# A change to a kernel

A Trainium2 kernel in Tile for eight cores. Each change is traced through the code before it is run; then its result is given, and at the end why.

## The inputs

From the reference program:

~~~python
D_MODEL = 1024
BATCH = 1
SEQ = 256
DEPTH = 2
GRID_W = 64
CTX_LEN = 256
N_MOD = 9
D_FF = 2816
N_BRANCH = 4
BRANCH_WIDTH = D_MODEL // 2
GLA_HEADS = 4
GLA_DV = BRANCH_WIDTH // GLA_HEADS
GLA_DK = GLA_DV // 2
GLA_RANK = 16
GLA_NORMALIZER = 16.0
GLA_CHUNK = 64
SGU_GROUPS = 4
SGU_GC = BRANCH_WIDTH // SGU_GROUPS
SGU_CHUNK = 128
FNET_GROUPS = 4
FNET_GC = BRANCH_WIDTH // FNET_GROUPS
CONV_TAPS = 3
EPS = 1e-6
IN_SIZES = (GLA_HEADS * GLA_DK, GLA_HEADS * GLA_DK, BRANCH_WIDTH, BRANCH_WIDTH, 2 * GLA_RANK,
            BRANCH_WIDTH, BRANCH_WIDTH, BRANCH_WIDTH, BRANCH_WIDTH, BRANCH_WIDTH, BRANCH_WIDTH)
COL_Q = GLA_HEADS * GLA_DK
COL_K = 2 * GLA_HEADS * GLA_DK
COL_V = COL_K + BRANCH_WIDTH
COL_R = COL_V + BRANCH_WIDTH
COL_A = COL_R + 2 * GLA_RANK
IN_WIDTH = COL_A + 6 * BRANCH_WIDTH
kernel_name = 'hybrid_gla_sgu_fnet_conv_dit_block'
_drawn_inputs = setup_float32
def setup_float32(seed: int = 0) -> dict:
    key = jax.random.key(0)
    ks = jax.random.split(key, 22)
    def nrm(k, shape, scale):
        return scale * jax.random.normal(k, shape, jnp.float32)
    return {
        'x': nrm(ks[0], (BATCH, SEQ, D_MODEL), 1.0),
        'c': nrm(ks[1], (BATCH, D_MODEL), 1.0),
        'ctx': nrm(ks[2], (BATCH, CTX_LEN, D_MODEL), 1.0),
        'c_ctx': nrm(ks[3], (D_MODEL,), 1.0),
        'w_ada': nrm(ks[4], (DEPTH, D_MODEL, N_MOD * D_MODEL), 0.5 * D_MODEL ** -0.5),
        'b_ada': nrm(ks[5], (DEPTH, N_MOD * D_MODEL), 0.02),
        'g_norm': 1.0 + nrm(ks[6], (DEPTH, 3, D_MODEL), 0.05),
        'w_ff1': nrm(ks[7], (DEPTH, 2, D_MODEL, D_FF), D_MODEL ** -0.5),
        'w_ff3': nrm(ks[8], (DEPTH, 2, D_MODEL, D_FF), D_MODEL ** -0.5),
        'w_ff2': nrm(ks[9], (DEPTH, 2, D_FF, D_MODEL), D_FF ** -0.5),
        'w_in': nrm(ks[10], (DEPTH, D_MODEL, IN_WIDTH), D_MODEL ** -0.5),
        'w_gla_a2': nrm(ks[11], (DEPTH, 2, GLA_RANK, GLA_HEADS * GLA_DK), GLA_RANK ** -0.5),
        'b_gla_a2': 2.0 + nrm(ks[12], (DEPTH, 2, GLA_HEADS * GLA_DK), 0.1),
        'g_gla_norm': 1.0 + nrm(ks[13], (DEPTH, GLA_HEADS, GLA_DV), 0.05),
        'w_sgu': nrm(ks[14], (DEPTH, SGU_GROUPS, SGU_CHUNK, SGU_CHUNK), 0.5 * SGU_CHUNK ** -0.5),
        'b_sgu': 1.0 + nrm(ks[15], (DEPTH, SGU_GROUPS, SGU_CHUNK), 0.1),
        'w_conv': nrm(ks[16], (DEPTH, CONV_TAPS, BRANCH_WIDTH), CONV_TAPS ** -0.5),
        'w_branch': nrm(ks[17], (DEPTH, N_BRANCH, BRANCH_WIDTH, D_MODEL), BRANCH_WIDTH ** -0.5),
        'w_gate': nrm(ks[18], (DEPTH, N_BRANCH, D_MODEL, D_MODEL), D_MODEL ** -0.5),
        'b_gate': nrm(ks[19], (DEPTH, N_BRANCH, D_MODEL), 0.02),
        'w_out': nrm(ks[20], (DEPTH, D_MODEL, D_MODEL), D_MODEL ** -0.5),
        'g_final': 1.0 + nrm(ks[21], (D_MODEL,), 0.05),
    }
def setup_float32(seed=0):
    import zlib
    import numpy as np
    out = dict(_drawn_inputs(seed))
    spreads = {}
    factors = {'b_gla_a2': 53.184, 'g_gla_norm': 7.203, 'b_gate': 8.0, 'w_gla_a2': 8.0, 'b_sgu': 2.702}
    for name, (base, spread) in spreads.items():
        noise = np.random.default_rng([zlib.crc32(name.encode()), seed]).standard_normal(out[name].shape)
        drawn = base * np.exp(spread * noise) if base else spread * noise
        out[name] = jnp.asarray(drawn.astype(out[name].dtype))
    for name, factor in factors.items():
        out[name] = (out[name] * factor).astype(out[name].dtype)
    return out
def setup_inputs():
    return {k: jnp.asarray(v).astype(jnp.bfloat16) for k, v in setup_float32(0).items()}
~~~

## The kernel

This version passes the check below. Parts that the changes do not touch are left out, as marked.

~~~python
import numpy as np
import ml_dtypes
import concourse.bass as bass
from concourse import mybir
BF = mybir.dt.bfloat16
F32 = mybir.dt.float32
ACT = mybir.ActivationFunctionType
ALU = mybir.AluOpType
# ... lines 9 to 15 stand in the diff
        "x": (None, eight, None),
        "ctx": (None, eight, None),
        "w_ff1": (None, None, None, eight),
        "w_ff3": (None, None, None, eight),
        "w_ff2": (None, None, eight, None),
    }
def _constants():
    P = 128
    t = np.arange(P)
    S, T = t[:, None], t[None, :]
    mf, mb, masks_f, masks_b = [], [], [], []
    for h in LEVELS:
# ... lines 28 to 30 left out
        mf.append(np.where(query, (S >= mid) & (S <= T), (S > T) & (S < mid)))
        mb.append(np.where(~query, (S >= T) & (S < mid), (S >= mid) & (S < T)))
        same = (S // (2 * h)) == (T // (2 * h))
        masks_f.append(same & (S < mid) & (T >= mid))
        masks_b.append(same & (S >= mid) & (T < mid))
    mf.append(S <= T)
    mb.append(S >= T)
# ... lines 38 to 41 left out
    cs = np.concatenate([np.cos(ang), np.sin(ang)], axis=1)
    parts = dict(
        ident=eye,
# ... lines 45 to 50 left out
        mf=np.concatenate(mf, axis=1),
        mb=np.concatenate(mb, axis=1),
        masks=np.concatenate(masks, axis=1),
    )
    offs, cols, o = {}, [], 0
    for k, v in parts.items():
# ... lines 57 to 59 left out
        cols.append(v)
    table = np.concatenate(cols, axis=1).astype(ml_dtypes.bfloat16)
    cl = []
    for half in range(2):
# ... lines 64 to 67 left out
        for f, sg in ((np.cos, 1.0), (np.sin, -1.0)):
            for src in (own, other):
                blocks.append(sg * sc * f(2 * np.pi * np.outer(src, own) / 256))
        cl.append(np.concatenate(blocks, axis=1))
# ... lines 72 to 83 left out
def kernel(tc, ins, outs):
    nc = tc.nc
    V, A, PE, SP, PO = nc.vector, nc.scalar, nc.tensor, nc.sync, nc.gpsimd
    offs, table, cl_np, vec_np = _constants()
    tab_d = nc.inline_tensor(table, name="k_tab")
    cl_d = nc.inline_tensor(cl_np, name="k_cl")
    vec_d = nc.inline_tensor(vec_np, name="k_vec")
    from contextlib import ExitStack
    es = ExitStack()
    with es:
        cpool = es.enter_context(tc.sbuf_pool(name="const", bufs=1))
        wpool = es.enter_context(tc.sbuf_pool(name="wts", bufs=1))
# ... lines 96 to 102 stand in the diff
            with tc.collective(replica_groups=GROUPS, shared_outs=[dst], sems=1, stream=stream) as cc:
                (recv,) = cc.sems
                inc = cc.remote_dma_broadcast_einops(dst, src, remote_sem=recv, repeat="R p f -> S p R f")
                cc.wait_inc(recv, inc, acquire=[dst])
        def alltoall(dst, src, stream):
            with tc.collective(replica_groups=GROUPS, shared_outs=[dst], sems=1, stream=stream) as cc:
                (recv,) = cc.sems
                inc = cc.remote_dma_broadcast_einops(dst, src, remote_sem=recv, rearrange="R p S f -> S p R f")
                cc.wait_inc(recv, inc, acquire=[dst])
        A.preload_act_table_set("natural_log_exp_and_others")
        pid = SP.partition_id()
# ... lines 114 to 121 left out
        def wload(out, in_, n, free=False):
            kk = out.shape[1]
            step = (kk + n - 1) // n
            for i in range(0, kk, step):
# ... lines 126 to 130 left out
                        reason="dma pacing",
                    )
                flow.append(ins_)
        tab = cpool.tile([128, table.shape[1]], BF, name="tab")
        early = offs["cs"][0]
        A.dma_start(out=tab[:, :early], in_=tab_d[:, :early])
        def C(k):
            a, b = offs[k]
            return tab[:, a:b]
        crow = cpool.tile([16, 128], BF, name="crow")
        SP.dma_start(out=crow[0:8, :], in_=ins["c"][0, :].rearrange("(k p) -> k p", p=128))
# ... lines 142 to 148 stand in the diff
        wada[0, 0] = wpool.tile([128, 8, 256], BF, name="wada00", tag="wada0")
        SP.dma_start(
            out=wada[0, 0][:],
            in_=ins["w_ada"][0, :, bass.ds(pid * 256, 256)].rearrange("(k p) c -> p k c", p=128),
        )
        vra = cpool.tile([128, 128], BF, name="vra")
        A.dma_start(out=vra[0:72, :], in_=ins["b_ada"][0].rearrange("(r p) -> r p", p=128))
        A.dma_start(out=vra[72:120, :], in_=ins["g_norm"].rearrange("l n (k p) -> (l n k) p", p=128))
        vrb = cpool.tile([128, 128], BF, name="vrb")
        A.dma_start(out=vrb[0:72, :], in_=ins["b_ada"][1].rearrange("(r p) -> r p", p=128))
        A.dma_start(out=vrb[72:80, :], in_=ins["g_final"].rearrange("(k p) -> k p", p=128))
        ffw = {}
        def load_ffn(l, j):
            a = wpool.tile([128, 8, 352], BF, name="w1", tag="w1", bufs=2)
            b = wpool.tile([128, 8, 352], BF, name="w3", tag="w3", bufs=2)
            c = wpool.tile([128, 3, 1024], BF, name="w2", tag="w2", bufs=2)
# ... lines 165 to 175 left out
        vec = cpool.tile([128, 6], F32, name="vec")
        SP.dma_start(out=vec[:], in_=vec_d[bass.ds(half, 1)].rearrange("o p c -> (o p) c"))
        cl = cpool.tile([128, 4, 128], BF, name="cl")
# ... lines 179 to 192 left out
        def load_mixer(l):
# ... lines 194 to 206 left out
            d["wa2"] = cpool.tile([128, 128], BF, name=f"wa2_{l}")
            PO.memset(d["wa2"][:], 0.0)
            d["ba2"] = cpool.tile([1, 2, 64], BF, name=f"ba2_{l}")
# ... lines 210 to 216 left out
            d["ws"] = cpool.tile([128, 128], BF, name=f"ws_{l}")
            SP.dma_start(out=d["ws"][:], in_=ins["w_sgu"][l, bass.ds(grp, 1)].rearrange("o i j -> (o i) j"))
            d["bs"] = cpool.tile([1, 128], BF, name=f"bs_{l}")
# ... lines 220 to 236 left out
        for s in range(2):
            pt = ps([128, 8, 32], BF)
            for k in range(8):
                PE.transpose(pt[:, k, :], xrow[s][:, k * 128 : (k + 1) * 128], C("ident")[0:32, 0:32])
            t = cpool.tile([128, 8, 32], F32, name=f"sT{s}")
            V.tensor_copy(t[:], pt[:])
            sT.append(t)
        epsc = cpool.tile([128, 1], F32, name="epsc")
        V.memset(epsc[:], EPS)
        def sig_into(o, x, scale=-1.0, bias=0.0):
            A.activation(o, x, ACT.Exp, scale=scale, bias=bias)
            A.activation(o, o, ACT.Ln, bias=1.0)
            A.activation(o, o, ACT.Exp, scale=-1.0)
        def rsqrt(y, x):
            A.activation(y, x, ACT.Ln, bias=epsc[:])
            A.activation(y, y, ACT.Exp, scale=-0.5)
        pt = ps([128, 16], BF)
# ... lines 254 to 270 stand in the diff
            t = cpool.tile([128, rows], F32, name=nm)
            V.tensor_copy(t[:], p[:, 0:rows])
            return t
# ... lines 274 to 300 stand in the diff
                bias.unsqueeze(2).to_broadcast([128, 8 * ntile, 2]), ALU.add,
            )
            mods[l, part] = m
        def mod_scale(l, n, sc):
            a = cpool.tile([128, 8, 2], F32, name=f"A{l}{n}")
            V.scalar_tensor_tensor(
                a[:], sc, 1.0, hold["gnorm"][:, l, n, :].unsqueeze(2).to_broadcast([128, 8, 2]), ALU.add, ALU.mult
            )
            return a
        def mod_first(l):
            m = mods[l, 0]
            mod[l, 0] = [mod_scale(l, 0, m[:, 8:16, :]), m[:, 0:8, :], None]
        def mod_rest(l):
            m = mods[l, 1]
            g0 = cpool.tile([128, 8, 2], F32, name=f"G{l}0")
            V.tensor_scalar(g0[:], m[:, 0:8, :], 0.5, None, ALU.mult)
            mod[l, 0][2] = g0
            mod[l, 1] = [mod_scale(l, 1, m[:, 16:24, :]), m[:, 8:16, :], m[:, 24:32, :]]
            g2 = cpool.tile([128, 8, 2], F32, name=f"G{l}2")
            V.tensor_scalar(g2[:], m[:, 48:56, :], 0.5, None, ALU.mult)
# ... lines 321 to 324 left out
        def spawn(prio, gen, at=0.0):
            tasks.append([prio, len(tasks), gen, at, None])
        def run():
            now = 0.0
            while tasks:
                def ready(t):
                    if t[4] is not None:
# ... lines 332 to 334 left out
                cand = [(r, t) for r, t in cand if r is not None]
# ... lines 336 to 356 left out
        clock = [0.0]
        def signal(ev, lat=0.0):
            events[ev] = clock[0] + lat
        U = 0.12
        def rms(s):
            sq = apool.tile([128, 8, 32], BF, name="sq", tag=f"sq{s}")
            A.activation(sq[:], sT[s][:], ACT.Square)
            pm = ps([128, 32])
            for k in range(8):
                PE.matmul(pm[:], C("onesd"), sq[:, k, :], start=(k == 0), stop=(k == 7))
# ... lines 367 to 393 stand in the diff
                    dt = 2 * b + d
                    for k in range(nk):
                        PE.matmul(p[:, d, :], lhs(k, dt), mov(k), start=(k == 0), stop=(k == nk - 1))
                for d in range(2):
                    dt = 2 * b + d
                    o = snd[:, :, dt, :]
                    i = p[:, d, :].rearrange("p (s t) -> p s t", t=32)
                    g = G[:, dt, s : s + 1]
                    if d == 0:
                        V.tensor_scalar(o, i, g, None, ALU.mult)
                    else:
                        A.activation(o, i, ACT.Copy, scale=g)
                if b < 3:
                    yield (2 * nk * U, 0)
            if done:
                signal(done)
            rcv = xpool.tile([128, 8, 8, 32], BF, name="yrcv", tag=f"rcv{s}", bufs=2)
            alltoall(rcv[:].rearrange("p r d t -> p r (d t)"), snd[:].rearrange("p r d t -> p r (d t)"), s)
            yield (2 * nk * U, 3.6)
            p = ps([128, 8, 32])
            for r in range(8):
                PE.matmul(p[:], C("ident"), rcv[:, r], start=(r == 0), stop=(r == 7))
            V.tensor_tensor(sT[s][:], sT[s][:], p[:], ALU.add)
            yield (8 * U, 1.1)
        def t_ffn(s, l, j, n, done=None):
            w1, w3, w2 = ffw[l, j]
            gT = apool.tile([128, 3, 256], BF, name="gT", tag=f"gT{s}")
            sp = ((0, 128), (128, 128), (256, 96))
            sas = []
            for m, (m0, mw) in enumerate(sp):
                pa = ps([128, 256])
                proj(pa[0:mw], lambda k: w1[:, k, m0 : m0 + mw], s)
                sa = apool.tile([128, 256], F32, name="sa", tag="sa", bufs=4)
                sig_into(sa[0:mw], pa[0:mw])
                V.tensor_tensor(sa[0:mw], sa[0:mw], pa[0:mw], ALU.mult)
                sas.append(sa)
                yield (8 * U, 0)
            for m, (m0, mw) in enumerate(sp):
                pb = ps([128, 256])
                proj(pb[0:mw], lambda k: w3[:, k, m0 : m0 + mw], s)
# ... lines 434 to 439 stand in the diff
                lambda k: gT[0 : kw[k], k, :], done,
            )
        def transp(dst, src, rows=128):
            PE.transpose(dst, src, C("ident")[0:rows, 0:rows])
        def t_gla_prep(s, l, natural, g):
            d = mxw[l]
            pa = ps([128, 256])
            o = pa[:].rearrange("p (r t) -> p r t", t=32)
            for k in range(8):
                q = k % 4
                PE.matmul(
                    o[32 * q : 32 * q + 32], d["wa"][:, k, :], hT[s][:, :, k, :],
                    start=(k < 4), stop=(k >= 4), skip_group_check=True,
                )
            if natural:
# ... lines 455 to 468 stand in the diff
                V.tensor_copy(kT[64:128, 0, :], pqk[64:128, order[0]])
                V.tensor_scalar(qT[0:64, :], pqk[0:64, order[0]], 0.125, None, ALU.mult)
                V.tensor_scalar(qT[64:128, :], pqk[0:64, order[0]], 0.125, None, ALU.mult)
            yield (8 * U, 0)
            pl = ps([128, 2, 128])
            for o in range(2):
                PE.matmul(pl[:, o, :], aT[:, o, :], d["wa2"][:], start=True, stop=False)
# ... lines 476 to 489 stand in the diff
            V.tensor_tensor(gl[:].rearrange("p o r c -> p (o r c)"), gg[:], ghf, ALU.subtract)
# ... lines 491 to 501 stand in the diff
                        for r, nm in enumerate(("mf", "mb")):
                            mv = C(nm)[:, b * 512 : (b + 1) * 512]
                            PE.matmul(
                                pe[64 * r : 64 * r + 64, :], src[:, 0, r, :], mv, start=st, stop=not st,
                                skip_group_check=True,
                            )
                    A.activation(
                        E[:, 4 * b : 4 * b + 4, :].rearrange("p l t -> p (l t)"), pe[:], ACT.Exp, scale=1.0 / 16
                    )
                g["E"] = E
            pk = ps([128, 2, 2, 64])
            for r, mk in enumerate(("mkf", "mkb")):
                PE.matmul(pk[:, :, r, :], C(mk), gh[:, :, r, :], start=True, stop=False)
                PE.matmul(pk[:, :, r, :], C(mk), gl[:, :, r, :], start=False, stop=True)
            pt = ps([128, 2])
# ... lines 517 to 527 stand in the diff
            yield (0.4 if natural else 1.6, 2.0)
        def final_state(l, kv_own, kv_oth, tot, ci):
            tt = apool.tile([128, 2], F32, name="tt", tag="tt")
            V.tensor_tensor(tt[:, 0:1], tot[:, 1:2], vec[:, ci + 1 : ci + 2], ALU.mult)
            V.tensor_tensor(tt[:, 1:2], tot[:, 0:1], vec[:, ci : ci + 1], ALU.mult)
            te = apool.tile([128, 2], F32, name="te", tag="te")
            A.activation(te[:], tt[:], ACT.Exp, scale=1.0 / 16)
            s1 = apool.tile([128, 128], F32, name="s1", tag="s1")
            V.tensor_scalar(s1[:], kv_own, te[:, 0:1], None, ALU.mult)
            s0 = cpool.tile([128, 128], F32, name=f"s0_{l}")
            V.scalar_tensor_tensor(s0[:], kv_oth, te[:, 1:2], s1[:], ALU.mult, ALU.add)
            hold["s0", l] = s0
            signal(f"state{l}", 1.5)
        def t_ctx_state(l):
            d = mxw[l]
            g = {}
            pvf = ps([128, 256])
            proj(pvf[:], lambda k: d["wv"][:, k, :], 1)
            vf = apool.tile([128, 2, 128], BF, name="vf", tag="vf")
            A.copy(vf[:].rearrange("p o t -> p (o t)"), pvf[:])
            yield (8 * U, 0)
# ... lines 549 to 551 left out
            pv = ps([128, 2, 128], BF)
            for o in range(2):
                transp(pv[:, o, :], vf[:, o, :])
            vt = apool.tile([128, 2, 128], BF, name="vt", tag="vt1")
            A.copy(vt[:], pv[:])
            yield (0.15, 0)
            yield from prep
            pkv = ps([128, 2, 128])
            for o in range(2):
                PE.matmul(pkv[:, o, :], g["kh"][:, o].rearrange("p r c -> p (r c)"), vt[:, o, :], start=True, stop=True)
            final_state(l, pkv[:, 0, :], pkv[:, 1, :], g["tot"], 4)
# ... lines 563 to 569 stand in the diff
                A.copy(snd[:, b, 0, :], p[:])
                V.tensor_copy(snd[:, b, 1, 0:128], p[:, 128:256])
                V.tensor_copy(snd[:, b, 1, 128:256], p[:, 0:128])
                if b < 3:
                    yield (8 * U, 0)
            rcv = xpool.tile([128, 8, 2, 128], BF, name="prcv", tag=f"rcv{s}", bufs=2)
            alltoall(
                rcv[:].rearrange("p r o t -> p r (o t)"), snd[:].rearrange("p g h t -> p (g h) t"), s
            )
            x["rcv"] = rcv
            signal(x["ev"] + "p", 3.8 + 8 * U)
            yield (8 * U, 0)
        def t_gates(s, l, x):
# ... lines 583 to 585 left out
            for b in range(2):
                for ct in range(2):
                    p = ps([128, 256])
                    proj(p[:], lambda k: d["wg"][:, b, k, ct * 128 : (ct + 1) * 128], s)
                    i = 4 * l + 2 * b + ct
                    e = apool.tile([128, 256], F32, name="ge", tag="ge", bufs=2)
                    A.activation(e[:], p[:], ACT.Exp, bias=hold["bg"][:, i : i + 1], scale=-1.0)
                    A.activation(e[:], e[:], ACT.Ln, bias=1.0)
                    A.activation(th[:, b, ct, :], e[:], ACT.Exp, scale=-1.0)
                    yield (8 * U, 0)
            signal(x["ev"] + "g")
        def t_gla(s, l, x):
            br = x["br"]
# ... lines 599 to 609 stand in the diff
                for r in range(2):
                    n = 8 if r == 0 else 7
                    lo = 64 * r
                    pS = ps([128, 4, 128])
                    w = min(4, n - 4 * b)
                    for i in range(w):
                        lv = 4 * b + i
                        if lv < 7:
                            PE.matmul(pS[:, i, :], K[lo : lo + 64, lv, :], Q[lo : lo + 64, lv, :], start=True, stop=True)
                        else:
                            PE.matmul(pS[:, i, :], kT[0:64, 0, :], qT[0:64, :], start=True, stop=True)
                    a = 8 * r + 4 * b
                    V.tensor_tensor(MA[:, a : a + w, :], pS[:, 0:w, :], masks[:, a : a + w, :], ALU.mult)
            yield (0.5, 0)
            yield x["ev"] + "p"
            rcv = x["rcv"]
            pv = ps([128, 2, 128], BF)
            for o in range(2):
# ... lines 628 to 656 stand in the diff
                yield (0.0, 1.5)
            po = ps([128, 128])
# ... lines 659 to 670 stand in the diff
            transp(pT[:], on[:])
            V.scalar_tensor_tensor(br[:, 0, :], pT[:], hold["ggla"][:, l : l + 1], sr[:], ALU.mult, ALU.mult)
            yield (0.1, 0)
            signal(x["ev"] + "o", 0.4)
        def t_rest(s, l, x):
            d = mxw[l]
            br = x["br"]
            yield x["ev"] + "p"
# ... lines 679 to 709 stand in the diff
                    zp[:, 0, 0:1], rcv[:, 6, 1, 127:128], vec[:, 2:3], rcv[:, 7, 1, 127:128], ALU.mult, ALU.mult
                )
                V.scalar_tensor_tensor(
                    zp[:, 0, 129:130], rcv[:, 6, 1, 0:1], vec[:, 3:4], rcv[:, 7, 1, 0:1], ALU.mult, ALU.mult
                )
                taps = [zp[:, :, i : i + 128] for i in range(3)]
                shp = [128, 1, 128]
            y = apool.tile(shp, F32, name="cy", tag=f"cy{s}")
            V.tensor_scalar(y[:], taps[0], cw[:, 3 * l : 3 * l + 1], None, ALU.mult)
            for i in (1, 2):
                V.scalar_tensor_tensor(y[:], taps[i], cw[:, 3 * l + i : 3 * l + i + 1], y[:], ALU.mult, ALU.add)
            V.tensor_tensor(r2(br[:, 3, :]), y[:], r2(rcv[:, 5, 0, :]), ALU.mult)
            yield (0.35, 1.5)
            pf = ps([128, 128])
            i = 0
            for f in range(2):
                for o in range(2):
                    PE.matmul(
                        pf[:], xc[:, o, f * 128 : (f + 1) * 128], cl[:, 2 * f + o, :], start=(i == 0), stop=(i == 3)
                    )
                    i += 1
            A.copy(br[:, 2, :], pf[:])
            yield (0.25, 0.8)
            pS = ps([128, 128])
            PE.matmul(pS[:], z[:], d["wsT"][:], start=True, stop=False)
            PE.matmul(pS[:], C("ones")[0:1, :], d["bs"][:], start=False, stop=True)
            V.tensor_tensor(br[:, 1, :], rcv[:, 2, 0, :], pS[:], ALU.mult)
            yield (0.15, 0)
            signal(x["ev"] + "r", 0.4)
        def t_back(s, l, x, done):
            d = mxw[l]
# ... lines 741 to 747 stand in the diff
                )
            rcv = xpool.tile([128, 8, 2, 128], BF, name="brcv", tag=f"rcv{s}", bufs=2)
            alltoall(
                rcv[:].rearrange("p r b t -> p r (b t)"), snd[:].rearrange("p b q t -> p (b q) t"), s
            )
            yield (0.0, 4.2)
            yield x["ev"] + "g"
            th = x["th"]
            m = apool.tile([128, 2, 256], BF, name="m", tag=f"m{s}")
            for ct in range(2):
                tm = []
                for b in range(2):
                    p = ps([128, 2, 128])
                    for g in range(4):
                        PE.matmul(
                            p[:], d["wbr"][:, b, g, ct * 128 : (ct + 1) * 128], rcv[:, 2 * g : 2 * g + 2, b, :],
# ... lines 764 to 766 left out
                    V.tensor_tensor(t[:], th[:, b, ct, :], p[:].rearrange("p h t -> p (h t)"), ALU.mult)
                    tm.append(t)
                V.tensor_tensor(m[:, ct, :], tm[0][:], tm[1][:], ALU.add)
                yield (8 * U, 1.0 if ct else 0.0)
            yield from t_tail(
# ... lines 772 to 775 left out
        def t_mixer(s, l, pr, done):
# ... lines 777 to 780 left out
            yield from t_front(s, l, x)
            yield pr[2]
            yield from t_back(s, l, x, done)
        def mixer_consts(l):
            d = mxw[l]
            p = ps([128, 128], BF)
            transp(p[:], d["ws"][:])
            d["wsT"] = cpool.tile([128, 128], BF, name=f"wsT{l}")
            V.tensor_copy(d["wsT"][:], p[:])
        def setup_b():
            vtb = vec_t(vrb, 96, "vtb")
            hold["vtb"] = vtb
            hold["gfin"] = vtb[:, 72:80]
            bg = cpool.tile([128, 8], F32, name="bg")
            V.tensor_scalar(bg[:], vtb[:, 80:88], -1.0, None, ALU.mult)
# ... lines 796 to 826 stand in the diff
            load_ffn(0, 1)
            wada[1, 0] = wpool.tile([128, 8, 256], BF, name="wada10", tag="wada0")
            wada[1, 1] = wpool.tile([128, 8, 896], BF, name="wada11", tag="wada")
            wload(wada[1, 0][:], ins["w_ada"][1, :, bass.ds(pid * 256, 256)].rearrange("(k p) c -> p k c", p=128), 2)
            wload(
                wada[1, 1][:], ins["w_ada"][1, :, bass.ds(pid * 896 + 2048, 896)].rearrange("(k p) c -> p k c", p=128), 4
            )
            load_ffn(1, 0)
            signal("wada1", 22.0)
            yield "wada1"
            yield from t_ada1()
            yield "x00_0"
            yield "x00_1"
            load_mixer(1)
            signal("mx1")
            yield "f01_0"
            yield "f01_1"
# ... lines 844 to 851 stand in the diff
            yield "ffw01"
            yield from t_ffn(0, 0, 1, 2, "f01_0")
            yield "ada1"
            yield from t_norm(0, 1, 0)
            yield from t_ffn(0, 1, 0, 0)
            yield from t_norm(0, 1, 1)
            yield "mx1"
            mixer_consts(1)
            yield from t_mixer(0, 1, (1, 6, 1), "x10_0")
            yield from t_norm(0, 1, 2)
# ... lines 862 to 869 stand in the diff
            yield from t_norm(1, 0, 2)
            yield "ffw01"
            yield from t_ffn(1, 0, 1, 2, "f01_1")
            yield "ada1"
            yield from t_norm(1, 1, 0)
            yield from t_ffn(1, 1, 0, 0)
# ... lines 876 to 881 stand in the diff
        spawn(2, t_ada0(), 3.0)
        spawn(4, t_load_ada1())
        run()
        rstd = rms(0)
        xa = apool.tile([128, 8, 32], F32, name="xa", tag="xa0")
        V.tensor_tensor(xa[:], sT[0][:], hold["gfin"].unsqueeze(2).to_broadcast([128, 8, 32]), ALU.mult)
        xo = apool.tile([128, 8, 32], BF, name="xo", tag="xo")
        V.tensor_tensor(xo[:], xa[:], rstd, ALU.mult)
        pf = ps([32, 8, 128], BF)
        for k in range(8):
# ... lines 892 to 897 left out
~~~

## The check

Each version is built for the chip and then run in the instruction-level simulator with its race detector on. The run must end, and the outputs must be finite and agree with the reference within bounds. A version can fail by a data race, a semaphore race, a deadlock, NaN or inf, wrong values, a read of memory that it has not written, or a refusal by the build. The simulator fills memory that was never written with NaN and refuses most reads of bytes that still belong to an earlier tile. Tile gives a tile its slot at its first write; tiles of one tag take their slots in the order in which the code first writes them, while other ready work may be reordered; a deadlock over slots is found when the kernel is built. The race detector takes semaphore waits and drains, with what follows from them, as order. Queue order serves between TensorE's matmuls and transposes, except in the row-tile case below; on another engine it does not order a compute instruction's write after an earlier compute instruction's read, whatever the distance. It also counts as data races, when nothing orders them, two engines on one PSUM bank and 32-partition quadrant, reads included; two matmuls from different row tiles of one tiling mode into one bank and quadrant; and two Pool instructions in which different Q7 cores both read or both write the same 16 partitions, the cores being counted from each operand's start partition. A wait on an engine's compute instruction covers its earlier compute instructions. Most reads of SBUF or PSUM bytes last written under another tensor's name are refused, padding included.

## Change 1, to the kernel above

~~~diff
--- before.py
+++ after.py
@@ -9,7 +9,6 @@
 GROUPS = [list(range(8))]
 EPS = 1e-6
 LEVELS = (64, 32, 16, 8, 4, 2, 1)
-DBG = None
 def input_shard_spec():
     eight = ("core_a", "core_b", "hbm")
     return {
@@ -96,7 +95,7 @@
         apool = es.enter_context(tc.sbuf_pool(name="acts", bufs=1))
         xpool = es.enter_context(tc.sbuf_pool(name="xch", bufs=1))
         ppool = es.enter_context(tc.psum_pool(name="ps", bufs=8))
-        es.enter_context(tc.manual_schedule(engines={mybir.EngineType.PE}))
+        es.enter_context(tc.manual_schedule(engines={mybir.EngineType.PE, mybir.EngineType.Activation, mybir.EngineType.DVE}))
         def ps(shape, dt=F32):
             return ppool.tile(shape, dt, name="ps", tag="ps")
         def allgather(dst, src, stream):
@@ -142,7 +141,7 @@
         A.dma_start(out=crow[8:16, :], in_=ins["c_ctx"].rearrange("(k p) -> k p", p=128))
         xrow = []
         for s, nm in enumerate(("x", "ctx")):
-            t = xpool.tile([32, 1024], BF, name="xrow", tag=f"snd{s}", bufs=2)
+            t = xpool.tile([32, 1024], BF, name="xrow", tag=f"snd{s}")
             A.dma_start(out=t[:], in_=ins[nm][0])
             xrow.append(t)
         wada = {}
@@ -254,17 +253,11 @@
         PE.transpose(pt[:], crow[:], C("ident")[0:16, 0:16])
         csg = cpool.tile([128, 16], F32, name="csg")
         sig_into(csg[:], pt[:])
-        csp = cpool.tile([128, 8, 32], BF, name="csp")
-        V.memset(csp[:], 0.0)
+        csp = cpool.tile([128, 8, 2], BF, name="csp")
         V.tensor_tensor(
-            csp[:, :, 0:2].rearrange("p k s -> p s k"),
+            csp[:].rearrange("p k s -> p s k"),
             csg[:].rearrange("p (s k) -> p s k", s=2), pt[:].rearrange("p (s k) -> p s k", s=2), ALU.mult,
         )
-        sel = cpool.tile([128, 2], F32, name="sel")
-        for s in range(2):
-            V.tensor_reduce(
-                sel[:, s : s + 1], C("ident")[:, s:128:32], axis=mybir.AxisListType.X, op=ALU.add
-            )
         def vec_t(src, rows, nm):
             p = ps([128, 128], BF)
             PE.transpose(p[:, 0:rows], src[0:rows, :], C("ident")[0:rows, 0:rows])
@@ -274,27 +267,18 @@
         hold, mod, hT, mods = {}, {}, {}, {}
         def adaln_mm(l, part, ntile):
             w = wada[l, part]
-            n = ntile * 128
-            row = apool.tile([128, n], F32, name="mrow", tag="mrow")
-            for c0 in range(0, n, 512):
-                cw = min(512, n - c0)
-                p = ps([128, 512])
-                for k in range(8):
-                    q = k % 4
-                    PE.matmul(
-                        p[32 * q : 32 * q + 32, 0:cw], csp[:, k, :], w[:, k, c0 : c0 + cw],
-                        start=(k < 4), stop=(k >= 4), skip_group_check=True,
-                    )
-                V.tensor_copy(row[:, c0 : c0 + cw], p[:, 0:cw])
-            return row
-        def adaln_out(l, part, ntile, row, bias):
             pt = ps([128, ntile, 2])
             for t in range(ntile):
-                PE.matmul(pt[:, t, :], row[:, t * 128 : (t + 1) * 128], sel[:], start=True, stop=True)
+                for k in range(8):
+                    PE.matmul(
+                        pt[:, t, :], w[:, k, t * 128 : (t + 1) * 128], csp[:, k, :], start=(k == 0), stop=(k == 7)
+                    )
             snd = cpool.tile([128, ntile * 2], F32, name=f"msnd{l}{part}")
             V.tensor_copy(snd[:], pt[:].rearrange("p t s -> p (t s)"))
             rcv = cpool.tile([128, 8, ntile * 2], F32, name=f"mrcv{l}{part}")
             allgather(rcv[:], snd[:], "m")
+            return rcv
+        def adaln_out(l, part, ntile, rcv, bias):
             m = cpool.tile([128, 8 * ntile, 2], F32, name=f"mod{l}{part}")
             V.tensor_tensor(
                 m[:], rcv[:].rearrange("p r (t s) -> p (r t) s", s=2),
@@ -367,27 +351,27 @@
             rstd = apool.tile([128, 32], F32, name="rstd", tag=f"rstd{s}")
             rsqrt(rstd[:], pm[:])
             return rstd[:].unsqueeze(1).to_broadcast([128, 8, 32])
-        def norm_gather(s, l, n):
+        def norm_gather(s, l, n, rstd=None):
             sc, sh = mod[l, n][0], mod[l, n][1]
-            rstd = rms(s)
+            rstd = rms(s) if rstd is None else rstd
             xa = apool.tile([128, 8, 32], F32, name="xa", tag=f"xa{s}")
             V.tensor_tensor(xa[:], sT[s][:], bcast(sc[:], s), ALU.mult)
             x2 = apool.tile([128, 8, 32], F32, name="x2", tag=f"x2{s}")
             V.tensor_tensor(x2[:], xa[:], rstd, ALU.mult)
             h = apool.tile([128, 8, 32], BF, name="hs", tag=f"hs{s}")
             V.tensor_tensor(h[:], x2[:], bcast(sh, s), ALU.add)
-            t = xpool.tile([128, 8, 8, 32], BF, name="hT", tag=f"hT{s}", bufs=2)
+            t = xpool.tile([128, 8, 8, 32], BF, name="hT", tag=f"hT{s}")
             allgather(t[:].rearrange("p r k t -> p r (k t)"), h[:].rearrange("p k t -> p (k t)"), s)
             hT[s] = t
         def proj(out, w, s):
             o = out.rearrange("p (r t) -> p r t", t=32)
             for k in range(8):
                 PE.matmul(o, w(k), hT[s][:, :, k, :], start=(k == 0), stop=(k == 7))
-        def t_norm(s, l, n):
-            norm_gather(s, l, n)
+        def t_norm(s, l, n, rstd=None):
+            norm_gather(s, l, n, rstd)
             yield (0.25, 5.2)
         def t_tail(s, G, nk, lhs, mov, done=None):
-            snd = xpool.tile([128, 8, 8, 32], BF, name="ysnd", tag=f"snd{s}", bufs=2)
+            snd = xpool.tile([128, 8, 8, 32], BF, name="ysnd", tag=f"snd{s}")
             for b in range(4):
                 p = ps([128, 2, 256])
                 for d in range(2):
@@ -434,6 +418,8 @@
                 V.tensor_tensor(gT[0:mw, m, :], sas[m][0:mw], pb[0:mw], ALU.mult)
                 yield (8 * U, 0.4 if m == 2 else 0)
             kw = (128, 128, 96)
+            if (l, j) == (0, 0):
+                yield "ada0"
             yield from t_tail(
                 s, mod[l, n][2], 3,
                 lambda k, dt: w2[0 : kw[k], k, dt * 128 : (dt + 1) * 128],
@@ -455,14 +441,14 @@
                 order = [slice(0, 128), slice(128, 256)]
             else:
                 order = [bass.ds(vhalf * 128, 128), bass.ds((1 - vhalf) * 128, 128)]
-            aT = apool.tile([128, 2, 128], BF, name="aT", tag="aT")
+            aT = apool.tile([128, 2, 128], BF, name="aT", tag=f"aT{s}")
             for o in range(2):
                 V.tensor_copy(aT[:, o, :], pa[:, order[o]])
             yield (3 * U, 0)
             pqk = ps([128, 256])
             proj(pqk[:], lambda k: d["wqk"][:, k, :], s)
-            kT = apool.tile([128, 2, 128], BF, name="kT", tag="kT")
-            qT = apool.tile([128, 128], BF, name="qT", tag="qT")
+            kT = apool.tile([128, 2, 128], BF, name="kT", tag=f"kT{s}")
+            qT = apool.tile([128, 128], BF, name="qT", tag=f"qT{s}")
             for o in range(2):
                 V.tensor_copy(kT[0:64, o, :], pqk[64:128, order[o]])
             if not natural:
@@ -476,14 +462,14 @@
                 PE.matmul(
                     pl[:, o, :], C("ones")[0:1, :], d["ba2"][:].rearrange("o r c -> o (r c)"), start=False, stop=True
                 )
-            ab = apool.tile([128, 256], F32, name="ab", tag="ab")
+            ab = apool.tile([128, 256], F32, name="ab", tag=f"ab{s}")
             plf = pl[:].rearrange("p o c -> p (o c)")
             A.activation(ab[:], plf, ACT.Abs)
             A.activation(ab[:], ab[:], ACT.Exp, scale=-1.0)
             A.activation(ab[:], ab[:], ACT.Ln, bias=1.0)
-            gg = apool.tile([128, 256], F32, name="gg", tag="gg")
-            gh = apool.tile([128, 2, 2, 64], BF, name="gh", tag="gh")
-            gl = apool.tile([128, 2, 2, 64], BF, name="gl", tag="gl")
+            gg = apool.tile([128, 256], F32, name="gg", tag=f"gg{s}")
+            gh = apool.tile([128, 2, 2, 64], BF, name="gh", tag=f"gh{s}")
+            gl = apool.tile([128, 2, 2, 64], BF, name="gl", tag=f"gl{s}")
             ghf = gh[:].rearrange("p o r c -> p (o r c)")
             V.scalar_tensor_tensor(ghf, plf, 0.0, ab[:], ALU.min, ALU.subtract)
             V.scalar_tensor_tensor(gg[:], plf, 0.0, ab[:], ALU.min, ALU.subtract)
@@ -491,11 +477,11 @@
             pkt = ps([128, 2, 64], BF)
             for o in range(2):
                 transp(pkt[:, o, :], kT[0:64, o, :], 64)
-            kt = apool.tile([128, 2, 64], BF, name="kt", tag="kt")
+            kt = apool.tile([128, 2, 64], BF, name="kt", tag=f"kt{s}")
             V.tensor_copy(kt[:], pkt[:])
             yield (0.4, 3.2)
             if not natural:
-                E = apool.tile([128, 8, 128], BF, name="E", tag="E")
+                E = apool.tile([128, 8, 128], BF, name="E", tag=f"E{s}")
                 for b in range(2):
                     pe = ps([128, 512])
                     for src, st in ((gh, True), (gl, False)):
@@ -517,11 +503,11 @@
             for o in range(2):
                 PE.matmul(pt[:, o : o + 1], gh[:, o].rearrange("p r c -> p (r c)"), C("ones")[:, 0:1], start=True, stop=False)
                 PE.matmul(pt[:, o : o + 1], gl[:, o].rearrange("p r c -> p (r c)"), C("ones")[:, 0:1], start=False, stop=True)
-            ek = apool.tile([128, 2, 2, 64], BF, name="ek", tag="ek")
+            ek = apool.tile([128, 2, 2, 64], BF, name="ek", tag=f"ek{s}")
             A.activation(ek[:], pk[:], ACT.Exp, scale=1.0 / 16)
-            tot = apool.tile([128, 2], F32, name="tot", tag="tot")
+            tot = apool.tile([128, 2], F32, name="tot", tag=f"tot{s}")
             V.tensor_copy(tot[:], pt[:])
-            kh = apool.tile([128, 2, 2, 64], BF, name="kh", tag="kh")
+            kh = apool.tile([128, 2, 2, 64], BF, name="kh", tag=f"kh{s}")
             for r in range(2):
                 V.tensor_tensor(kh[:, :, r, :], ek[:, :, r, :], kt[:], ALU.mult)
             g.update(kh=kh, tot=tot, kT=kT, qT=qT)
@@ -563,7 +549,7 @@
             yield (0.15, 0)
         def t_front(s, l, x):
             d = mxw[l]
-            snd = xpool.tile([128, 4, 2, 256], BF, name="psnd", tag=f"snd{s}", bufs=2)
+            snd = xpool.tile([128, 4, 2, 256], BF, name="psnd", tag=f"snd{s}")
             for b in range(4):
                 p = ps([128, 256])
                 proj(p[:], lambda k: d["wty"][:, k, b * 128 : (b + 1) * 128], s)
@@ -599,11 +585,11 @@
             g = {}
             yield from t_gla_prep(s, l, False, g)
             E, kh, tot, kT, qT = (g[k] for k in ("E", "kh", "tot", "kT", "qT"))
-            Q = apool.tile([128, 8, 128], BF, name="Q", tag="Q")
-            K = apool.tile([128, 7, 128], BF, name="K", tag="K")
+            Q = apool.tile([128, 8, 128], BF, name="Q", tag=f"Q{s}")
+            K = apool.tile([128, 7, 128], BF, name="K", tag=f"K{s}")
             V.tensor_tensor(Q[:], E[:], qT[:].unsqueeze(1).to_broadcast([128, 8, 128]), ALU.mult)
             V.tensor_tensor(K[:], E[:, 0:7, :], kT[:, 0:1, :].to_broadcast([128, 7, 128]), ALU.mult)
-            MA = apool.tile([128, 15, 128], BF, name="MA", tag="MA")
+            MA = apool.tile([128, 15, 128], BF, name="MA", tag=f"MA{s}")
             masks = C("masks").rearrange("p (b t) -> p b t", t=128)
             yield (0.0, 0.8)
             for b in range(2):
@@ -628,29 +614,29 @@
                 transp(pv[:, o, :], rcv[:, 0, o, :])
             vt = apool.tile([128, 2, 128], BF, name="vt", tag=f"vt{s}")
             A.copy(vt[:], pv[:])
-            rt = apool.tile([128, 128], F32, name="rt", tag="rt")
+            rt = apool.tile([128, 128], F32, name="rt", tag=f"rt{s}")
             sig_into(rt[:], rcv[:, 1, 0, :])
-            sr = apool.tile([128, 128], F32, name="sr", tag="sr")
+            sr = apool.tile([128, 128], F32, name="sr", tag=f"sr{s}")
             V.tensor_tensor(sr[:], rt[:], rcv[:, 1, 0, :], ALU.mult)
             yield (0.15, 0.5)
             pkv = ps([128, 2, 128])
             for o in range(2):
                 if o == 1 or s == 1:
                     PE.matmul(pkv[:, o, :], kh[:, o].rearrange("p r c -> p (r c)"), vt[:, o, :], start=True, stop=True)
-            Si = apool.tile([128, 128], BF, name="Si", tag="Si")
+            Si = apool.tile([128, 128], BF, name="Si", tag=f"Si{s}")
             if s == 1:
                 V.tensor_scalar(Si[:], pkv[:, 1, :], vec[:, 0:1], None, ALU.mult)
                 final_state(l, pkv[:, 0, :], pkv[:, 1, :], tot, 0)
                 yield (0.15, 2.0)
             else:
-                kvo = apool.tile([128, 128], F32, name="kvo", tag="kvo")
+                kvo = apool.tile([128, 128], F32, name="kvo", tag=f"kvo{s}")
                 V.tensor_copy(kvo[:], pkv[:, 1, :])
-                te = apool.tile([128, 1], F32, name="tex", tag="tex")
+                te = apool.tile([128, 1], F32, name="tex", tag=f"tex{s}")
                 A.activation(te[:], tot[:, 1:2], ACT.Exp, scale=1.0 / 16)
                 yield (0.1, 0)
                 yield f"state{l}"
                 s0 = hold["s0", l]
-                t1 = apool.tile([128, 128], F32, name="sm1", tag="sm1")
+                t1 = apool.tile([128, 128], F32, name="sm1", tag=f"sm1{s}")
                 V.scalar_tensor_tensor(t1[:], s0[:], te[:], kvo[:], ALU.mult, ALU.add)
                 V.tensor_tensor(t1[:], t1[:], s0[:], ALU.subtract)
                 V.scalar_tensor_tensor(Si[:], t1[:], vec[:, 0:1], s0[:], ALU.mult, ALU.add)
@@ -659,12 +645,12 @@
             for b in range(15):
                 PE.matmul(po[:], MA[:, b, :], vt[:, 0, :], start=(b == 0), stop=False)
             PE.matmul(po[:], Q[:, 7, :], Si[:], start=False, stop=True)
-            ss = apool.tile([128, 1], F32, name="oss", tag="oss")
-            sq = apool.tile([128, 128], F32, name="osq", tag="osq")
+            ss = apool.tile([128, 1], F32, name="oss", tag=f"oss{s}")
+            sq = apool.tile([128, 128], F32, name="osq", tag=f"osq{s}")
             A.activation(sq[:], po[:], ACT.Square, scale=128.0 ** -0.5, accum_out=ss[:])
-            rs = apool.tile([128, 1], F32, name="ors", tag="ors")
+            rs = apool.tile([128, 1], F32, name="ors", tag=f"ors{s}")
             rsqrt(rs[:], ss[:])
-            on = apool.tile([128, 128], BF, name="on", tag="on")
+            on = apool.tile([128, 128], BF, name="on", tag=f"on{s}")
             V.tensor_scalar(on[:], po[:], rs[:], None, ALU.mult)
             yield (1.0, 1.8)
             pT = ps([128, 128], BF)
@@ -679,31 +665,31 @@
             rcv = x["rcv"]
             pz = ps([128, 128], BF)
             transp(pz[:], rcv[:, 3, 0, :])
-            zr = apool.tile([128, 128], F32, name="zr", tag="zr")
+            zr = apool.tile([128, 128], F32, name="zr", tag=f"zr{s}")
             A.copy(zr[:], pz[:])
-            st = apool.tile([128, 6], F32, name="bst", tag="bst")
+            st = apool.tile([128, 6], F32, name="bst", tag=f"bst{s}")
             V.bn_stats(st[:], zr[:])
-            ag = apool.tile([128, 2], F32, name="bag", tag="bag")
+            ag = apool.tile([128, 2], F32, name="bag", tag=f"bag{s}")
             V.bn_aggr(ag[:], st[:])
-            rv = apool.tile([128, 1], F32, name="brv", tag="brv")
+            rv = apool.tile([128, 1], F32, name="brv", tag=f"brv{s}")
             rsqrt(rv[:], ag[:, 1:2])
-            z = apool.tile([128, 128], BF, name="z", tag="z")
+            z = apool.tile([128, 128], BF, name="z", tag=f"z{s}")
             V.tensor_scalar(z[:], zr[:], ag[:, 0:1], rv[:], ALU.subtract, ALU.mult)
             px = ps([128, 2, 256])
             for o in range(2):
                 PE.matmul(px[:, o, :], rcv[:, 4, o, :], C("cs"), start=True, stop=True)
-            xc = apool.tile([128, 2, 256], BF, name="xc", tag="xc")
+            xc = apool.tile([128, 2, 256], BF, name="xc", tag=f"xc{s}")
             A.copy(xc[:], px[:])
             cw = hold["wconv"]
             if s == 0:
-                zp = apool.tile([128, 2, 66], BF, name="zp0", tag="zp0")
+                zp = apool.tile([128, 2, 66], BF, name="zp0", tag=f"zp0{s}")
                 PO.memset(zp[:], 0.0)
                 r2 = lambda a: a.rearrange("p (r t) -> p r t", r=2)
                 V.tensor_tensor(zp[:, :, 1:65], r2(rcv[:, 6, 0, :]), r2(rcv[:, 7, 0, :]), ALU.mult)
                 taps = [zp[:, :, i : i + 64] for i in range(3)]
                 shp = [128, 2, 64]
             else:
-                zp = apool.tile([128, 1, 130], BF, name="zp1", tag="zp1")
+                zp = apool.tile([128, 1, 130], BF, name="zp1", tag=f"zp1{s}")
                 r2 = lambda a: a.unsqueeze(1)
                 V.tensor_tensor(zp[:, :, 1:129], r2(rcv[:, 6, 0, :]), r2(rcv[:, 7, 0, :]), ALU.mult)
                 V.scalar_tensor_tensor(
@@ -741,7 +727,7 @@
             br = x["br"]
             yield x["ev"] + "r"
             yield x["ev"] + "o"
-            snd = xpool.tile([128, 2, 4, 256], BF, name="bsnd", tag=f"snd{s}", bufs=2)
+            snd = xpool.tile([128, 2, 4, 256], BF, name="bsnd", tag=f"snd{s}")
             for b in (1, 0):
                 V.tensor_copy(
                     snd[:, b], br[:, 2 * b : 2 * b + 2, :].rearrange("p b t -> p (b t)").unsqueeze(1).to_broadcast([128, 4, 256])
@@ -796,31 +782,28 @@
             hold["bg"] = bg
             hold["wconv"] = vtb[:, 88:94]
             hold["ggla"] = vtb[:, 94:96]
-        row0 = adaln_mm(0, 0, 2)
+        rcv0 = adaln_mm(0, 0, 2)
         vta = vec_t(vra, 120, "vta")
         hold["gnorm"] = vta[:, 72:120].rearrange("p (l n k) -> p l n k", l=2, n=3)
-        adaln_out(0, 0, 2, row0, vta[:, 0:16])
-        mod_first(0)
         load_mixer(0)
         def t_ada0():
             r = adaln_mm(0, 1, 7)
-            yield (1.0, 0.8)
+            setup_b()
+            yield (3.0, 3.0)
             adaln_out(0, 1, 7, r, vta[:, 16:72])
             mod_rest(0)
-            setup_b()
-            yield (0.3, 0)
+            signal("ada0")
         def t_ada1():
             vtb = hold["vtb"]
             r = adaln_mm(1, 0, 2)
-            yield (0.4, 0.8)
+            yield (0.8, 3.0)
             adaln_out(1, 0, 2, r, vtb[:, 0:16])
             mod_first(1)
             r = adaln_mm(1, 1, 7)
-            yield (1.0, 0.8)
+            yield (3.0, 3.0)
             adaln_out(1, 1, 7, r, vtb[:, 16:72])
             mod_rest(1)
-            yield (0.2, 0)
-            signal("ada1", 3.0)
+            signal("ada1")
         def t_load_ada1():
             yield "f00_0"
             yield "f00_1"
@@ -844,8 +827,9 @@
             load_ffn(1, 1)
             signal("ff11")
         def t_x():
-            yield from t_norm(0, 0, 0)
+            yield from t_norm(0, 0, 0, rstd0[0])
             yield from t_ffn(0, 0, 0, 0, "f00_0")
+            yield "ada0"
             yield from t_norm(0, 0, 1)
             yield from t_mixer(0, 0, (2, 5, 1), "x00_0")
             yield from t_norm(0, 0, 2)
@@ -862,8 +846,9 @@
             yield "ff11"
             yield from t_ffn(0, 1, 1, 2)
         def t_c():
-            yield from t_norm(1, 0, 0)
+            yield from t_norm(1, 0, 0, rstd0[1])
             yield from t_ffn(1, 0, 0, 0, "f00_1")
+            yield "ada0"
             yield from t_norm(1, 0, 1)
             mixer_consts(0)
             yield from t_mixer(1, 0, (0, 6, 3), "x00_1")
@@ -876,6 +861,9 @@
             yield from t_norm(1, 1, 1)
             yield "mx1"
             yield from t_ctx_state(1)
+        rstd0 = [rms(0), rms(1)]
+        adaln_out(0, 0, 2, rcv0, vta[:, 0:16])
+        mod_first(0)
         signal("ffw01")
         spawn(1, t_x())
         spawn(0, t_c())
~~~

### Trace

1. The hunks in order.
- `DBG = None` is deleted.
- `manual_schedule` goes from PE to PE, Activation and DVE.
- `xrow` on tags snd0/snd1 drops `bufs=2`, taking the pool default of 1.
- `csp` becomes [128,8,2]; the memset and `sel` go.
- `adaln_mm` now uses weights as stationary and `csp` as moving, sends, gathers and returns `rcv`; `adaln_out` only adds the bias. Tag mrow disappears.
- `norm_gather`/`t_norm` take `rstd`; hT{s} and snd{s} drop to one slot.
- `t_ffn` yields "ada0" before the tail for (0,0).
- Work tiles of prep, gla and rest get per-stream tags.
- `t_ada0`, `t_ada1`, `t_x` and `t_c` are re-timed; `rstd0`, `adaln_out(0,0)` and `mod_first(0)` move to the end of setup.

2. New matmul: `PE.matmul(pt[:, t, :], w[:, k, t*128:(t+1)*128], csp[:, k, :], start=(k == 0), stop=(k == 7))`. Stationary is [128,128] BF, moving [128,2] BF, output [128,2] F32. With `ntile=7`, `pt` takes 56 bytes of one bank. For t=0, k=0 clears the bits and k=1..7 add. For t=1 the start clears the bank's bits, but t=0 has finished and its data stay, as the Trainium skill's PSUM page states (bits cleared, not data). For t=6 the same. Groups never interleave. All rows 0–127 are used, so no row tiles mix. Values: the old form summed four row quadrants through `sel`; the new one sums k directly. Column pairs (t,s) match the unchanged `snd` layout and `rcv` view. This closes as equal.

3. Is `csp` fully written? `csp[:].rearrange("p k s -> p s k")` covers 2×8 elements, the whole tile, from `csg` and `pt` as (s k). One input is in PSUM, which DVE allows. The removed memset covered only padding columns 2..31, which no longer exist. `sel` has no remaining printed reader.

4. Names and order at setup. `rcv0 = adaln_mm(0,0,2)` uses `csp` and `wada[0,0]`, both earlier. `vta` comes next. `adaln_out(0,0,2,rcv0,vta[:,0:16])` stands before the spawns, then `mod_first(0)` sets `mod[0,0]` with None at index 2. That None is read by `t_tail(s, mod[l,n][2], ...)`. Can it be read before `mod_rest(0)`? The new `yield "ada0"` for (0,0) precedes the expression, and `signal("ada0")` follows `mod_rest(0)`. The expression is evaluated after the yield, so G is the tile.

5. `setup_b()` now precedes the yield in `t_ada0`, so `vtb`, `bg`, `wconv` and `ggla` exist before "ada0". Both streams wait "ada0" before `t_norm(.,0,1)`, hence before gates and mixer. `t_ada1` reads `hold["vtb"]` after "f00_0", later still. "ada1" follows `mod_rest(1)`.

6. `rstd0 = [rms(0), rms(1)]`: tags sq0, sq1, rstd0, rstd1. Each is read in the first `norm_gather` of its stream, before that stream's next `rms`. A single slot suffices.

7. One slot for hT{s}: could the next gather's first write wait on a reader placed later in a manual order? Readers are `proj` and the `wa` matmul. First: `t_norm(1,0,0)` then `t_ffn`, whose six projections precede its tail. Middle: in the mixer `t_front`, gates and gla read; `t_back` yields "r", "o" and "g" before `t_tail`, and `t_norm(.,.,2)` comes after. Last: the context stream ends with `t_ctx_state(1)`, with no later gather. Every old reader is emitted before the next writer.

8. One slot for snd{s}: order is xrow, ysnd, psnd, bsnd, ysnd. The xrow readers are setup transposes. Each snd is consumed by its own `alltoall` before the next is written, with a received result between. Peers' landing buffers rcv{s} keep two slots and are declared as `shared_outs`. No cycle appears.

9. Per-stream work tiles. Under fixed ACT and DVE orders a shared single-slot tag open across a yield could cycle. aT, kT, qT, gh, E, Q, K, MA and the others now carry `{s}`. Within one stream the next use is a layer later. tt, te and s1 remain shared, but are opened and closed inside `final_state`, which has no yield; `vf` is only the context's. "ge" is written and read by ACT alone without a yield between.

10. "sa" is still shared with `bufs=4`, three tiles per `t_ffn`, held until the `w3` loop. Can both streams hold more than four? If `t_x` has emitted two `w1` steps and `t_c` then emits three, the fifth tile's Exp waits on a `w3` multiply that is later on DVE: a cycle. First trip: `t_c` norm starts at 0, ready near 5.45; `t_x` ready near 5.7. If the lower number goes first, as the spawn priorities suggest, `t_c` with zero-latency yields emits `w1` and `w3` wholly, six steps of 0.96. At most three are open and all are then used. `t_x` starts next; `t_c` then yields "ada0" before its tail, which has no sa, and `t_ada0` at priority 2 comes behind `t_x`, so `t_x` finishes its five remaining steps first. Later trips depend on the selection lines of `run`, which are left out. After the first FFN `t_c` reaches its second FFN after its mixer, while `t_x` waits on `state0` and runs its own mixer. The place stays a possibility, not shown.

11. PSUM slots: eight, each printed tile is read in the step that writes it, so at most a few are open. In PE order the readers on ACT and DVE follow directly, with no later-yield reader apart from those short steps.

12. Space: the doubled tags add MA 3840, Q 2048, E 2048, K 1792, ab and gg 1024 each, xc 1024, and about 6.4 KiB in smaller ones, near 19 KiB. Dropped: 4096 bytes on each of four tags, 16 KiB, mrow 3584 and csp 480, near 20 KiB. No net growth of note.

13. Weight DMAs: `load_ffn(1,0)` needs the slots of (0,0), and `t_load_ada1` yields "f00_0" and "f00_1" first; before `load_mixer(1)` it yields "x00_0" and "x00_1". The releases are already emitted. The pacing lines are left out.

14. Weighing: no certain fault appears. The riskiest access is the first write of a single-slot `hT` under three fixed orders, closed by the "r", "o", "g" yields and the tail preceding `t_norm`. The shared "sa" tag is the remaining risk of a build-time deadlock. The forecast is a pass.

Verdict before the run: it passes the check (chance of passing: 70 in 100).

### Result

The version deadlocked.

~~~text
concourse.bass_interp.DeadlockException: Deadlock detected!
Tile sa_1780 (needed by I-1781, InstActivation from kernel.py::246) is waiting for a slot of tag 'sa' (without tag= or offset=, a tile's tag is its name) of pool 'acts' (bufs=4); all of that tag's slots are held by sa_1713, sa_1727, sa_1752, sa_1766.
Tile w3_1930 (needed by I-1934, InstDMACopy from kernel.py::125) is waiting for a slot of tag 'w3' (without tag= or offset=, a tile's tag is its name) of pool 'wts' (bufs=2); all of that tag's slots are held by w3_626, w3_644.
If the tiles on a line above must be live at the same time, raise bufs= for their tag or give some of them another tag.
Core 0, ins I-1782, InstActivation from kernel.py::247 deadlocked waiting for instruction I-1781, InstActivation from kernel.py::246 to complete in instruction I-1782
Core 0, ins I-1783, InstActivation from kernel.py::248 deadlocked waiting for instruction I-1782, InstActivation from kernel.py::247 to complete in instruction I-1783
Core 0, ins I-1784, InstTensorTensor from kernel.py::412 deadlocked waiting for instruction I-1783, InstActivation from kernel.py::248 to complete in instruction I-1784
Core 0, ins I-1784, InstTensorTensor from kernel.py::412 deadlocked waiting for instruction I-1781, InstActivation from kernel.py::246 to complete in instruction I-1784
Core 0, ins I-1794, InstTensorTensor from kernel.py::418 deadlocked waiting for instruction I-1784, InstTensorTensor from kernel.py::412 to start in instruction I-1794
Core 0, ins I-1804, InstTensorTensor from kernel.py::418 deadlocked waiting for instruction I-1794, InstTensorTensor from kernel.py::418 to start in instruction I-1804
Core 0, ins I-1814, InstTensorTensor from kernel.py::418 deadlocked waiting for instruction I-1784, InstTensorTensor from kernel.py::412 to complete in instruction I-1814
[cut]
~~~

## Trying a fix

Step 10 found this: `sa_1780`, written by I-1781, is the fifth tile on tag `sa` with `bufs=4`; `sa_1713` and `sa_1727` belong to the other stream. The change fixed ACT and DVE order yet left this tag shared. Three slots per stream are needed.

~~~diff
--- before.py
+++ after.py
@@ -408,5 +408,5 @@
                 pa = ps([128, 256])
                 proj(pa[0:mw], lambda k: w1[:, k, m0 : m0 + mw], s)
-                sa = apool.tile([128, 256], F32, name="sa", tag="sa", bufs=4)
+                sa = apool.tile([128, 256], F32, name="sa", tag=f"sa{s}", bufs=3)
                 sig_into(sa[0:mw], pa[0:mw])
                 V.tensor_tensor(sa[0:mw], sa[0:mw], pa[0:mw], ALU.mult)
~~~

Each `t_ffn` opens three `sa` tiles, and its own `w3` multiplies precede its stream's next `t_ffn`, so neither stream can block the other on this tag. Six slots of 1024 bytes replace four, adding 2 KiB per partition, less than the slots dropped elsewhere. The `w3_1930` wait likely follows from the stall; should it rest on left-out load lines instead, a second deadlock would show. A pass is likelier. Chance of passing: 75 in 100.

The patched version was refused by the build.

~~~text
ValueError: Not enough space for pool "xch" with 32 kb per partition, max_allocated=0 in MemoryType.SB. There was 31.96875 kb per partition left
Pool allocated at kernel.py:96
~~~

### A second try, on top of the first

The run does not test the first cause: the build stopped earlier, because the patch fell short on space. `xch` needs 32 KiB per partition: `hT0`, `hT1`, `snd0` and `snd1` at 4096 bytes each, and `rcv0` and `rcv1` at two slots of 4096. Only 31.96875 KiB is left, 32 bytes too little. The `sa` edit went from four slots of 1024 bytes to six, 2048 more in `acts`; without it 33.96875 KiB would have been left. The six slots must stay, so at least 32 bytes must come from elsewhere. The change doubled `osq`, [128, 128] F32 or 512 bytes, without need: its tile is written by one `Square` activation, only `accum_out` is used afterwards, and no yield or reader holds it. Sharing that tag again frees 512 bytes.

~~~diff
--- before.py
+++ after.py
@@ -647,5 +647,5 @@
             PE.matmul(po[:], Q[:, 7, :], Si[:], start=False, stop=True)
             ss = apool.tile([128, 1], F32, name="oss", tag=f"oss{s}")
-            sq = apool.tile([128, 128], F32, name="osq", tag=f"osq{s}")
+            sq = apool.tile([128, 128], F32, name="osq", tag="osq")
             A.activation(sq[:], po[:], ACT.Square, scale=128.0 ** -0.5, accum_out=ss[:])
             rs = apool.tile([128, 1], F32, name="ors", tag=f"ors{s}")
~~~

With 512 bytes back, 32.46875 KiB is left for the 32 KiB of `xch`. The shared `osq` slot is released by its single ACT write, so the next write in ACT order never waits on a later instruction. Six `sa` slots remain, three per stream. The open risk is that the wait of `w3_1930`, or another order under the three fixed engines, was a fault of its own; the build has not yet reached that point. Chance of passing: 77 in 100.

The patched version passed the check.

The run, which was not made on a chip, confirms that the patched version builds and passes; nothing tested the `osq` edit alone. The patch cures the fault and gives up only the separate `osq` slots, whose writes ACT's fixed order already sequences. "The six slots must stay" is too strong: a `w3` step before the third `sa` tile would make two per stream enough. No other printed place needs mending.

## Why change 1 failed

Under a manual order a tile's first write waits for a slot whose release that order may put later. That comes from adding `mybir.EngineType.Activation` and `mybir.EngineType.DVE` to `manual_schedule` while `sa` stayed shared. Before the change only PE was manual, so ready `w3` multiplies could be reordered ahead.

The refusal of the first patch is of another kind: the pools share each partition's bytes, so slots added in `acts` are taken from `xch`.

On a chip. The build stops while the instructions are being ordered, so no program exists and nothing reaches a chip.

The trace in hindsight. Step 10 found the place and asked the right question, then set the first trip aside on a timetable and left the later trips as a possibility. `w3_626` and `w3_644` are too close in number to have a first FFN between them, so they are likely the two loads that follow "f00_0" and "f00_1", and the `sa` tiles are numbered after both. The timetable of the first trip is therefore not refuted; the open question about the later trips was the fault. The printed code bounds it without any schedule: two streams can need up to six tiles against `bufs=4`. Nothing printed keeps the streams out of each other's `t_ffn` of the same trip: both wait on the same "ada0" and "ada1" events, which there put neither stream's `t_ffn` behind the other's.

Step 3 said that the removed memset covered only padding columns; it covered all of `csp`, but columns 0 and 1 were overwritten by the product, so the conclusion stands.

Step 9 holds for the single-slot tags it lists; "sa", with four slots, crosses yields without `{s}`, as step 10 itself noted.

Step 12 compared what the change adds with what it drops and gave no room left; the refused build shows that two more `sa` slots were already too much.

Step 13 speaks of the loads `load_ffn(1,0)` and `load_mixer(1)`; `w3_1930` is numbered after both `w3_626` and `w3_644` and is likely the load of `load_ffn(1, 1)`, which it does not weigh. That wait is gone in the patched version, whose edits touch no weight tile, so it was a consequence of the `sa` cycle.

Step 14 ranked the `hT` slots above "sa" and forecast a pass.

To carry over. When a change puts ACT and DVE under a manual order, count for every tag shared by interleaved generators the tiles that can be open across yields in all of them together, and compare that sum with `bufs`. Where the sum is larger, show from the emitted order or from an event that the generators cannot reach it together; an estimated timetable with left-out selection lines does not show that. Before adding slots, check the room left per partition, and leave shared a tag whose tile is done with at its single write.
